# A change to a kernel

A Trainium2 kernel in raw Bass. Each change is traced through the code before it is run; then its result is given, and at the end why.

## The inputs

From the reference program:

~~~python
D_MODEL = 1024
BATCH = 1
SEQ = 256
DEPTH = 1
DEC_BATCH = 8
DEC_SEQ = 8
PAST_LEN = 2048
PAGE_SIZE = 128
D_MIX = D_MODEL
D_CONV = D_MIX // 2
D_HGRN = D_MIX - D_CONV
CONV_WIDTH = 3
CONV_GROUPS = 8
HGRN_EXPAND = 128
HGRN_HEADS = D_HGRN // HGRN_EXPAND
DK = HGRN_EXPAND
DV = D_HGRN // HGRN_HEADS
CHUNK = 64
N_EXPERTS = 32
TOP_K = 4
D_FF = D_MODEL
SWIGLU_LIMIT = 7.0
SWIGLU_ALPHA = 1.702
EPS = 1e-6
D_PROJ = 3 * D_CONV + 4 * D_HGRN
kernel_name = "hybrid_shortconv_hgrn2_moe_step"
_drawn_inputs = setup_inputs
def setup_inputs(seed: int = 0) -> dict:
    key = jax.random.key(seed)
    ks = jax.random.split(key, 24)
    nrm = lambda k, s, sc: jax.random.normal(k, s, jnp.float32) * sc
    return {
        "x_prompt": nrm(ks[0], (BATCH, SEQ, D_MODEL), 1.0),
        "x_sample": nrm(ks[1], (DEC_BATCH, DEC_SEQ, D_MODEL), 1.0),
        "state_conv": nrm(ks[2], (DEPTH, DEC_BATCH, CONV_WIDTH - 1, D_CONV), 1.0),
        "state_hgrn": nrm(ks[3], (DEPTH, DEC_BATCH, HGRN_HEADS, DK, DV), 0.3),
        "lb_logits": nrm(ks[4], (DEPTH + 1, D_HGRN), 0.5),
        "norm_mix_w": 1.0 + nrm(ks[5], (DEPTH, D_MODEL), 0.02),
        "w_in": nrm(ks[6], (DEPTH, D_MODEL, D_PROJ), D_MODEL ** -0.5),
        "conv_w": nrm(ks[7], (DEPTH, CONV_WIDTH, D_CONV), CONV_WIDTH ** -0.5),
        "conv_b": nrm(ks[8], (DEPTH, D_CONV), 0.01),
        "gnorm_w": 1.0 + nrm(ks[9], (DEPTH, D_HGRN), 0.02),
        "w_out": nrm(ks[10], (DEPTH, D_MIX, D_MODEL), D_MIX ** -0.5),
        "norm_ffn_w": 1.0 + nrm(ks[11], (DEPTH, D_MODEL), 0.02),
        "router_w": nrm(ks[12], (DEPTH, D_MODEL, N_EXPERTS), D_MODEL ** -0.5),
        "router_b": nrm(ks[13], (DEPTH, N_EXPERTS), 0.01),
        "w_gate": nrm(ks[14], (DEPTH, N_EXPERTS, D_MODEL, D_FF), D_MODEL ** -0.5),
        "b_gate": nrm(ks[15], (DEPTH, N_EXPERTS, D_FF), 0.01),
        "w_up": nrm(ks[16], (DEPTH, N_EXPERTS, D_MODEL, D_FF), D_MODEL ** -0.5),
        "b_up": nrm(ks[17], (DEPTH, N_EXPERTS, D_FF), 0.01),
        "w_down": nrm(ks[18], (DEPTH, N_EXPERTS, D_FF, D_MODEL), D_FF ** -0.5),
        "b_down": nrm(ks[19], (DEPTH, N_EXPERTS, D_MODEL), 0.01),
        "final_norm_w": 1.0 + nrm(ks[20], (D_MODEL,), 0.02),
    }
def setup_inputs(seed=0):
    import zlib
    import numpy as np
    out = dict(_drawn_inputs(seed))
    spreads = {}
    factors = {'b_gate': 8.0, 'b_up': 22.028, 'b_down': 8.0, 'final_norm_w': 8.622}
    for name, (base, spread) in spreads.items():
        noise = np.random.default_rng([zlib.crc32(name.encode()), seed]).standard_normal(out[name].shape)
        drawn = base * np.exp(spread * noise) if base else spread * noise
        out[name] = __import__('jax').numpy.asarray(drawn.astype(out[name].dtype))
    for name, factor in factors.items():
        out[name] = (out[name] * factor).astype(out[name].dtype)
    return out
~~~

## The kernel

This version passes the check below. Parts that the changes do not touch are left out, as marked.

~~~python
import concourse.bass as bass
from concourse import mybir
from contextlib import ExitStack
def hybrid_shortconv_hgrn2_moe_step(nc, A):
    f32, bf16, u8 = mybir.dt.float32, mybir.dt.bfloat16, mybir.dt.uint8
    i32, u32 = mybir.dt.int32, mybir.dt.uint32
    ALU, ACT, AX = mybir.AluOpType, mybir.ActivationFunctionType, mybir.AxisListType
    D = 1024
    KT = D // 128
    NP, NSEQ, LS = 256, 8, 8
    NT = NP + NSEQ * LS
    TOK = [(0, 128), (128, 128), (256, 64)]
    NH = 4
    E = 32
    SLOTS = 64
    ROUNDS = NT // SLOTS
    HALF = D // 2
    WIDE = [D, D, HALF]
# ... lines 19 to 21 left out
    NR = 16
    W_CHUNK = {"f": (2, 8), "q": (4, 6), "i": (6, 10), "g": (8, 12), "cg": (10, 2), "vc": (12, 4), "bg": (14, 0)}
    L_S0, L_BIAS, L_WOUT, L_EXP = 0, 18, 20, 24
    LPE = 12
    PER_BODY = 4
    BODIES = E // PER_BODY
# ... lines 28 to 33 stand in the diff
    UNITS = ([("f", h) for h in range(NH)] + [("q", h) for h in range(NH)]
             + [("i", c, b) for c in range(2) for b in range(2)] + [("i", 0, 2)] + [("g", h) for h in range(NH)]
             + [("cg", c) for c in range(NH)] + [("vc", c) for c in range(NH)] + [("bg", c) for c in range(NH)])
    UIDX = {u: n for n, u in enumerate(UNITS)}
# ... lines 38 to 43 left out
    for n, u in enumerate(UNITS):
# ... lines 45 to 50 left out
    LAST = [0, 6, 3]
# ... lines 52 to 56 left out
    with ctx:
        def sb(name, shape, dt=f32):
            return ctx.enter_context(nc.sbuf_tensor(name, shape, dt))
        def sem(name):
            return ctx.enter_context(nc.semaphore(name))
        ring = sb("ring", [128, NR, 2048])
        x = sb("x", [128, 2 * D + HALF])
        R1 = sb("R1", [128, 5120])
        R2 = sb("R2", [128, 2560])
        R3 = sb("R3", [128, 4608])
        R4 = sb("R4", [128, 2632])
        def view(region, at, pattern=None, **kw):
            n = 1
            for v in kw.pop("shape"):
                n *= v
            ap = region[:, at:at + n]
            return ap.rearrange(pattern, **kw) if pattern else ap
        xb = [x[:, 0:D], x[:, D:2 * D], x[:, 2 * D:2 * D + HALF]]
        hT = view(R1, 0, "p (k t) -> p k t", shape=(8, NT), k=8)
        qP = view(R1, 2560, "p (h t) -> p h t", shape=(4, NT), h=4)
        kS = view(R1, 3840, "p (h t) -> p h t", shape=(4, NT), h=4)
        vSel = [view(R1, at, "p (b d) -> p b d", shape=(4, 128), b=4) for at in (2560, 3072)]
        h2p = R1[:, 0:4608].bitcast(bf16).rearrange("p (s b d) -> p s b d", s=3, b=3)
        yout = view(R1, 0, "p (b d) -> p b d", shape=(3, D), b=3)
        junk2 = view(R1, 3072, shape=(D,))
        mixT = view(R2, 0, "p (k t) -> p k t", shape=(8, NT), k=8)
# ... lines 83 to 89 stand in the diff
        v = view(R3, 3072, "p (b d) -> p b d", shape=(3, 512), b=3)
        xs = [view(R1, 2560, shape=(D,)), view(R1, 3584, shape=(D,)), view(R2, 0, shape=(HALF,))]
        histRows = view(R3, 3072, shape=(512,))
        maskIn = view(R3, 3584, "p (l t) -> p l t", shape=(NLEV, 128), l=NLEV)
        h2f = view(R3, 0, "p (b d) -> p b d", shape=(2, D), b=2)
        kTok = view(R3, 1280, "p (n d) -> p n d", shape=(10, 128), n=10)
        stP = view(R3, 0, "p (h d) -> p h d", shape=(4, 128), h=4)
        tailT = view(R3, 4096, shape=(512,))
        x2T = view(R3, 3072, "p (k t) -> p k t", shape=(8, 128), k=8)
        ga, gs, gu, gt, xgs, xgT, hidT, yrest, hid = [view(R3, 512 * n, shape=(512,)) for n in range(9)]
        ysb = R1[:, 4608:5120].bitcast(bf16).rearrange("p (s d) -> p s d", s=2)
        ysb = [ysb[:, 0, :], ysb[:, 1, :], R4[:, 2240:2496].bitcast(bf16)]
        cv = view(R4, 0, "p (c t) -> p c t", shape=(4, NT), c=4)
        u = view(R4, 1280, "p (c t) -> p c t", shape=(4, NT + 2 + 2 * NSEQ), c=4)
        junk = view(R4, 0, shape=(D,))
        bias3 = R4[:, 0:1536].bitcast(bf16).rearrange("p (m d) -> p m d", m=3)
        oh = view(R4, 1536, "p (b k e) -> p b k e", shape=(3, TOPK, E), b=3, k=TOPK)
        PT = R4[:, 1920:1920 + NT].bitcast(bf16).rearrange("p (n t) -> p n t", n=2)
        consts = sb("consts", [128, 128 * 4 + 34 + 8 + 8 + 32])
        ident, tri, ones, iota2 = [consts[:, 128 * n:128 * n + 128] for n in range(4)]
# ... lines 110 to 121 left out
        rw = sb("rw", [128, 8, E])
        rb = sb("rb", [128, E])
# ... lines 124 to 130 left out
        st = sb("st", [128, 24])
        f8 = sb("f8", [128, 4, NSEQ])
        lg = sb("lg", [128, 3, E])
# ... lines 134 to 136 left out
        comb = sb("comb", [128, 3, E + 1])
        sel = sb("sel", [128, 3, E], bf16)
        posm = sb("posm", [128, 3, E + 1])
        cmax = sb("cmax", [128, 1])
        roundsT = sb("rounds", [128, 1], i32)
        P = sb("P", [128, 4, 2 * SLOTS], bf16)
        eh = sb("eh", [128, 2, SLOTS], bf16)
        ps = ctx.enter_context(nc.psum_tensor("ps", [128, 8, 512], f32))
# ... lines 145 to 150 stand in the diff
        s0In, biasIn, fnwIn = sem("s0_in"), sem("bias_in"), sem("fnw_in")
        s0Out, stOut, tailOut, yOut = sem("s0_out"), sem("state_out"), sem("tail_out"), sem("y_out")
        parMM, histMM, xTMM, projMM, levMM, oMM = sem("par_mm"), sem("hist_mm"), sem("xT_mm"), sem("proj_mm"), sem("lev_mm"), sem("o_mm")
        s0qMM, s0qOut = sem("s0q_mm"), sem("s0q_out")
        ssMM, kTokMM, stPMM, stSMM, tailMM = sem("ss_mm"), sem("ktok_mm"), sem("stp_mm"), sem("sts_mm"), sem("tail_mm")
        woutMM, x2TMM, lgMM, posMM = sem("wout_mm"), sem("x2T_mm"), sem("lg_mm"), sem("pos_mm")
        wUsed = sem("w_used")
# ... lines 158 to 164 left out
        sigDone, xgOut, gtOut, hidTOut = sem("sig_done"), sem("xg_out"), sem("gt_out"), sem("hidT_out")
# ... lines 166 to 175 left out
        posShift, zeroed, moeDone, finDone, normed = sem("pos_shift"), sem("zeroed"), sem("moe_done"), sem("fin_done"), sem("normed")
        lastMM = sem("last_mm")
        yHigh, yRest, yMid, yLow = sem("y_high"), sem("y_rest"), sem("y_mid"), sem("y_low")
        aloneP, aloneV, aloneT = sem("alone_pool"), sem("alone_dve"), sem("alone_pe")
# ... lines 180 to 186 stand in the diff
        w_out = A["w_out"][0].rearrange("(k p) n -> p k n", p=128)
        w_exp = [A[n][0].rearrange("e (p j) n -> e p (j n)", j=8) for n in ("w_gate", "w_up", "w_down")]
        b_exp = [A[n][0] for n in ("b_gate", "b_up", "b_down")]
        s0 = ring[:, L_S0:L_S0 + 2, :].rearrange("p s (n d) -> p (s n) d", d=128)
        s0v = s0.rearrange("p (b h) d -> p b h d", h=NH)
        biasRaw = ring[:, L_BIAS % NR:L_BIAS % NR + 2, :].rearrange("p s n -> p (s n)")
        def slot_k(L, cols):
            return ring[:, L % NR, :].rearrange("p (k n) -> p k n", n=cols)
# ... lines 195 to 198 left out
        START = 1
        def bank(h):
            return 2 + 2 * (h % 2) + h // 2
        def credit(eng, *sems):
            for s in sems:
                eng.sem_inc(s, START)
        def count_of_rounds(eng):
            return eng.value_load(roundsT[0:1, :], min_val=1, max_val=ROUNDS)
        def further_rounds(eng, one_round, close_round=lambda r: None, rounds=None):
            rounds = count_of_rounds(eng) if rounds is None else rounds
# ... lines 209 to 222 left out
        def _(sp):
            def load_matrix(e, m, s):
                sp.dma_start(ring[:, s:s + 4, :].rearrange("p s n -> p (s n)"), w_exp[m][e]).then_inc(ringIn[s], 16)
            def load_half(e, m, s, half, arrived):
# ... lines 227 to 234 stand in the diff
                sp.dma_start(xb[b], A["x_prompt"][0, t0:t0 + n, :]).then_inc(xIn[b], 16)
            sp.dma_start(ident, A["consts"][:, 0:128]).then_inc(identIn, 16)
            xs_in = A["x_sample"].rearrange("s t d -> (s t) d")
            for half in range(2):
                sp.dma_start(xb[2][64 * half:64 * half + 64], xs_in[:, HALF * half:HALF * half + HALF]).then_inc(xIn[2], 16)
            sp.dma_start(consts[:, 128:], A["consts"][:, 128:]).then_inc(constIn, 16)
# ... lines 241 to 244 left out
            sp.dma_start(s0, A["state_hgrn"][0].rearrange("b h k v -> k (b h) v")).then_inc(s0In, 16)
# ... lines 246 to 248 left out
            sp.wait_ge(projMM, load_done(L_BIAS + 1 - NR))
            for m in range(3):
                for part in range(4):
                    sp.dma_start(biasRaw[32 * part:32 * part + 32, D * m:D * m + D], b_exp[m]).then_inc(biasIn, 16)
            for c in range(4):
                sp.wait_ge(projMM, load_done(L_WOUT + c - NR))
                sp.dma_start(slot_k(L_WOUT + c, D), w_out[:, 2 * c:2 * c + 2, :]).then_inc(ringIn[(L_WOUT + c) % NR], 16)
# ... lines 256 to 277 stand in the diff
                    sp.wait_ge(wUsed, 4 * (i - 4) + 4 + START)
                    load_half(e, m, s, 1, lateIn[s // 4])
            sp.sem_inc(endIn, 16)
            def body(first, it, halves=False, ends=False):
# ... lines 282 to 288 stand in the diff
                            sp.wait_ge(wUsed, used(3))
                            load_quarter(e, m, s, 2, lateIn[s // 4])
                            sp.wait_ge(wUsed, used(4))
                            load_quarter(e, m, s, 3, endIn)
                        else:
                            sp.wait_ge(wUsed, used(4))
                            load_half(e, m, s, 1, lateIn[s // 4])
                    else:
# ... lines 297 to 305 stand in the diff
                body(0, it)
            for n in range(BODIES - FINE, BODIES):
                body(0, n, halves=True, ends=n == BODIES - 1)
            sp.wait_ge(roundsDone, 1)
            def all_loads(r):
                with sp.Fori(0, BODIES) as it:
                    body(r * (LPE * E), it)
            further_rounds(sp, all_loads)
            yp = A["y_prompt"][0].rearrange("(b p) d -> b p d", p=128)
            ys = A["y_sample"].rearrange("s t d -> (s t) d")
            for b in range(2):
                sp.wait_ge(finDone, b + 1)
                sp.dma_start(yp[b], yout[:, b, :]).then_inc(yOut, 16)
            sp.wait_ge(finDone, 3)
            for half in range(2):
                sp.dma_start(ys[:, HALF * half:HALF * half + HALF], yout[64 * half:64 * half + 64, 2, 0:HALF]).then_inc(yOut, 16)
# ... lines 322 to 326 left out
        def _(pool):
            credit(pool, ehDone)
            pool.wait_ge(xIn[2], 32)
            pool.dma_start(rw[:], A["router_w"][0].rearrange("(k p) e -> p k e", p=128)).then_inc(routerIn, 16)
            pool.dma_start(rb[:], A["router_b"][0].partition_broadcast(128)).then_inc(routerIn, 16)
            pool.wait_ge(s0qMM, 2)
            pool.wait_ge(f8Out, 1)
            for h in range(NH):
                pool.tensor_tensor(s0v[:, :, h, :], s0v[:, :, h, :], f8[:, h, :].unsqueeze(2).broadcast_to([128, 8, 128]),
                                   ALU.mult).then_inc(s0Scaled, 1)
            pool.wait_ge(oMM, NH)
            for p in range(2):
                pool.tensor_tensor(vSel[p], v[:, 2, 128 * p:128 * p + 128].unsqueeze(1).broadcast_to([128, 4, 128]),
                                   seqMask[:, 0:4].unsqueeze(2).broadcast_to([128, 4, 128]), ALU.mult).then_inc(vSelDone, 1)
            pool.wait_ge(stSOut, NH)
            pool.dma_start(A["new_hgrn_sample"][0].rearrange("b h k v -> k (b h) v"), s0).then_inc(s0Out, 16)
            for n in range(2):
                pool.wait_ge(unitOut[n], UNITS_OF[n])
            pool.tensor_copy(tail[:, :, 0:2], u[:, :, NP:NP + 2])
# ... lines 346 to 355 stand in the diff
            pool.wait_ge(tailIn, 1)
            def one_round(r):
                pool.wait_ge(ehDone, r * (E + 1) + START)
                pool.wait_ge(wUsed, r * (LPE * E) + START)
                pick(slice(0, 1), 0)
                with pool.Fori(0, BODIES) as it:
                    for j in range(PER_BODY):
                        pool.wait_ge(wUsed, r * (LPE * E) + (it * (LPE * PER_BODY) + LPE * j) + START)
                        pick(bass.ds(it * PER_BODY + (j + 1), 1), (j + 1) % 2)
# ... lines 365 to 368 left out
        def _(act):
            credit(act, sigDone, xgOut, gtOut, hidTOut, yHigh, yMid)
            act.dma_start(parRows[:], A["par_rows"]).then_inc(parIn, 16)
            act.dma_start(histRows[0:16, :], A["state_conv"][0].rearrange("b w c -> (b w) c")).then_inc(histIn, 16)
            act.wait_ge(epsOut, 1)
            act.activation(st[:, 22:23], epsT[:], ACT.Sqrt).then_inc(warm, 1)
            for b in range(3):
# ... lines 376 to 378 left out
                act.activation(junk[:, 0:WIDE[b]], xb[b], ACT.Square, accum_out=st[:, b:b + 1]).then_inc(ssqDone, 1)
                if b < 2:
                    act.wait_ge(ssqDone, b + 1)
                    total = st[:, b:b + 1]
                else:
                    act.wait_ge(foldMM, 1)
                    total = ps[:, 7, 0:1]
                act.activation(st[:, 3 + b:4 + b], total, ACT.Sqrt, bias=epsT[:], scale=1.0 / D).then_inc(rootDone, 1)
            act.dma_start(maskIn, A["lev_mask"]).then_inc(maskInSem, 16)
# ... lines 388 to 435 left out
            act.dma_start(A["new_hgrn_prompt"][0, 0].rearrange("h k v -> k h v"), stP).then_inc(stOut, 16)
# ... lines 437 to 439 left out
            act.activation(b3, biasRaw[:, 0:3 * D], ACT.Copy).then_inc(biasPart, 1)
            act.wait_ge(biasRest, 1)
            act.activation(b3[64:128], biasRaw[64:128, 0:3 * D], ACT.Copy).then_inc(biasPart, 1)
            act.wait_ge(biasRest, 2)
            act.activation(b3[96:128], biasRaw[96:128, 0:3 * D], ACT.Copy).then_inc(biasDone, 1)
            act.wait_ge(stOut, 16)
            def square2(b):
# ... lines 447 to 449 left out
                act.activation(h2f[:, b % 2, 0:WIDE[b]], xb[b], ACT.Square, accum_out=st[:, 9 + b:10 + b]).then_inc(ssq2Done, 1)
            def root2(b):
                if b < 2:
                    act.wait_ge(ssq2Done, b + 1)
                    total = st[:, 9 + b:10 + b]
                else:
                    act.wait_ge(foldMM, 2)
                    total = ps[:, 4, 0:1]
                act.activation(st[:, 12 + b:13 + b], total, ACT.Sqrt, bias=epsT[:], scale=1.0 / D).then_inc(root2Done, 1)
            def part(b, p):
                act.wait_ge(resid if p else normed, b + 1)
                act.activation(h2p[:, p, b, 0:WIDE[b]], h2f[:, b % 2, 0:WIDE[b]], ACT.Copy).then_inc(partDone, 1)
# ... lines 462 to 464 left out
            def bring_table(func, n):
                act.wait_ge(warm, n)
                act.activation(st[:, 22:23], epsT[:], func).then_inc(warm, 1)
# ... lines 468 to 483 left out
            act.dma_start(A["new_conv_prompt"][0, 0], tailT[0:2, :]).then_inc(tailOut, 16)
            act.dma_start(A["new_conv_sample"][0].rearrange("b w c -> (b w) c"), tailT[2:18, :]).then_inc(tailOut, 16)
            def one_round(r):
# ... lines 487 to 491 left out
                def keep_slots(m, scattered, par):
                    act.wait_ge(gtMM, m + 1 + START)
                    act.wait_ge(scatMM, scattered + START)
                    act.activation(PT[:, par, :], ps[:, 5, 0:NT], ACT.Copy).then_inc(gtOut, 1)
# ... lines 496 to 501 left out
                with act.Fori(0, BODIES) as it:
                    for j in range(PER_BODY):
                        e = e0 + (it * PER_BODY + j)
                        m = p0 + (it * PER_BODY + (j + 1))
# ... lines 506 to 510 left out
                        act.wait_ge(wUsed, e * LPE + START)
                        act.activation(hidT, ps[:, 4, :], ACT.Copy).then_inc(hidTOut, 1)
                        keep_slots(m, e * 3 + 3, (j + 1) % 2)
                        act.wait_ge(wUsed, e * LPE + LPE + START)
# ... lines 515 to 522 left out
            for b in range(3):
                act.wait_ge(moeDone, b + 1)
                if b:
                    act.wait_ge(finSq, b)
                act.activation(junk2[:, 0:WIDE[b]], xb[b], ACT.Square, accum_out=st[:, b:b + 1]).then_inc(finSq, 1)
                if b < 2:
                    act.wait_ge(finSq, b + 1)
# ... lines 530 to 536 stand in the diff
            count = {}
            def did(ins, s=step):
                ins.then_inc(s, 1)
                count[s.name] = count.get(s.name, 0) + 1
                return s, count[s.name]
# ... lines 542 to 545 left out
            TT, TS, STT = dve.tensor_tensor, dve.tensor_scalar, dve.scalar_tensor_tensor
# ... lines 547 to 554 left out
            def scale_rows(b):
                dve.wait_ge(rootDone, b + 1)
                need(did(dve.reciprocal(st[:, 6 + b:7 + b], st[:, 3 + b:4 + b])))
                TS(xs[b], xb[b], st[:, 6 + b:7 + b], None, ALU.mult).then_inc(scaleDone, 1)
            LB, CW, CB, GN, NM, NF, NG = 0, 8, 20, 24, 28, 36, 44
            def norm_columns(b):
                t0, n = TOK[b]
                dve.wait_ge(xTMM, b + 1)
                if b < 2:
                    TT(hT[:, :, t0:t0 + n], ps[:, 2 + 2 * b:4 + 2 * b, :].rearrange("p a (k t) -> p (a k) t", t=128),
                       par[:, NM:NM + 8].unsqueeze(2).broadcast_to([128, 8, n]), ALU.mult).then_inc(hTOut, 1)
# ... lines 566 to 706 left out
            TT(biasRaw[64:128, 0:3 * D], biasRaw[64:128, 0:3 * D], b3[64:128], ALU.subtract).then_inc(biasRest, 1)
            dve.wait_ge(biasPart, 2)
            dve.wait_ge(biasRest, 1)
            TT(biasRaw[96:128, 0:3 * D], biasRaw[96:128, 0:3 * D], b3[96:128], ALU.subtract).then_inc(biasRest, 1)
            WB = [0, 2, 4]
            def add_mixer(b):
                dve.wait_ge(woutMM, b + 1)
                mixed = ps[:, WB[b]:WB[b] + 2, :].rearrange("p a n -> p (a n)") if b < 2 else ps[:, WB[b], :]
                TT(xb[b], xb[b], mixed, ALU.add).then_inc(x2Done, 1)
# ... lines 716 to 724 left out
            def norm_rows(b):
# ... lines 726 to 728 left out
                TS(h2f[:, b % 2, 0:WIDE[b]], xb[b], st[:, 15 + b:16 + b], None, ALU.mult).then_inc(normed, 1)
            def remainder(b, p):
                hf = h2f[:, b % 2, 0:WIDE[b]]
                dve.wait_ge(partDone, 2 * b + 1 + p)
                if p == 0:
                    dve.wait_ge(normed, b + 1)
                    TT(hf, hf, h2p[:, 0, b, 0:WIDE[b]], ALU.subtract).then_inc(resid, 1)
                else:
                    dve.wait_ge(resid, b + 1)
                    TT(h2p[:, 2, b, 0:WIDE[b]], hf, h2p[:, 1, b, 0:WIDE[b]], ALU.subtract).then_inc(h2Parts, 1)
# ... lines 739 to 799 left out
            def one_round(r):
# ... lines 801 to 815 left out
                def add_rows(m0, e, par):
                    dve.wait_ge(gatesDone, m0 + START)
                    for b in range(3):
# ... lines 819 to 821 left out
                        STT(xb[b], rows, gates[:, par, b:b + 1], xb[b], ALU.mult, ALU.add).then_inc(accDone, 1)
# ... lines 823 to 848 left out
                with dve.Fori(0, BODIES) as it:
                    for j in range(PER_BODY):
                        e = e0 + (it * PER_BODY + j)
                        m = p0 + (it * PER_BODY + (j + 1))
                        prepare(m, bass.ds(it * PER_BODY + (j + 1), 1))
                        add_rows(p0 + (it * PER_BODY + j), e, (j + 1) % 2)
                        dve.wait_ge(wUsed, e * LPE + 4 + START)
# ... lines 856 to 859 left out
                        dve.wait_ge(wUsed, e * LPE + 8 + START)
# ... lines 861 to 864 left out
                        STT(hid, gu, 1.0, gt, ALU.add, ALU.mult).then_inc(hidDone, 1)
                        dve.wait_ge(accDone, e * 3 + 3 + START)
                        keep_gates(m, bass.ds(it * PER_BODY + (j + 1), 1), (j + 1) % 2)
                        gathered(m)
                        split_rows(e)
                dve.wait_ge(prep, p0 + (E + 1) + START)
                dve.sem_inc(aloneV, 1)
                TS(posm[:], posm[:], -float(SLOTS), None, ALU.add).then_inc(posShift, 1)
                dve.wait_ge(accDone, (e0 + E) * 3 + START)
                dve.wait_ge(xgTOut, (r + 1) * (E + 1) + START)
                dve.sem_inc(aloneV, 1)
# ... lines 876 to 891 stand in the diff
        def _(pe):
            MM, TR = pe.matmul, pe.transpose
            credit(pe, wUsed, xgMM, gtMM, xgTMM, hidTMM, scatMM)
            def keep_busy(n):
                for _ in range(n):
                    MM(ps[:, 1, :], busy[:, 0:128], busy[:, 128:640], start=True, stop=True)
# ... lines 898 to 903 left out
            def sum_halves(column, out):
                for half in range(2):
                    ins = MM(out[64 * half:64 * half + 64], fold[:], column, start=True, stop=True)
                return ins
            for b in range(3):
                if b == 2:
                    pe.wait_ge(ssqDone, 3)
                    pe.wait_ge(foldOut, 1)
                    sum_halves(st[:, 2:3], ps[:, 7, 0:1]).then_inc(foldMM, 1)
                    keep_busy(1)
                pe.wait_ge(scaleDone, b + 1)
                for k in range(WIDE[b] // 128):
# ... lines 916 to 925 left out
            for item in SCHED:
                kind = item[0]
                if item in UIDX:
# ... lines 929 to 932 left out
                    if kind == "i":
# ... lines 934 to 936 left out
                        pe.wait_ge(ringIn[L % NR], ring_value(L))
# ... lines 938 to 945 left out
                    else:
                        L, half = l0 + item[1] // 2, item[1] % 2
                        pe.wait_ge(ringIn[L % NR], ring_value(L))
# ... lines 949 to 1014 left out
                elif kind == "ss":
# ... lines 1016 to 1019 left out
                    MM(ps[:, 6 + h % 2, 0:NT], ones, sc[:, h, 0:NT], start=True, stop=True).then_inc(ssMM, 1)
# ... lines 1021 to 1032 left out
                elif kind == "stp":
                    pe.wait_ge(kTokOut, 1)
                    pe.wait_ge(mixDone, NH)
                    for h in range(NH):
                        for b in range(2):
                            ins = MM(ps[:, 6, 128 * h:128 * h + 128], kTok[:, 2 * h + b, :], v[:, b, 128 * h:128 * h + 128],
                                     start=(b == 0), stop=(b == 1))
                    ins.then_inc(stPMM, 1)
                elif kind == "sts":
# ... lines 1042 to 1045 left out
                    for n in range(4):
                        rows = slice(32 * n, 32 * n + 32)
                        ins = MM(ps[:, 2 + n, :], kTok[rows, 8 + p, :], vSel[p][rows].rearrange("p b d -> p (b d)"),
# ... lines 1049 to 1055 left out
            def wout(b, k_tiles):
                t0, n = TOK[b]
                for k in k_tiles:
                    L = L_WOUT + k // 2
                    w = slot_k(L, D)[:, k % 2, :]
                    if b == 0 and k % 2 == 0:
                        pe.wait_ge(ringIn[L % NR], ring_value(L))
# ... lines 1063 to 1068 stand in the diff
                pe.wait_ge(x2Done, b + 1)
                if b:
                    pe.wait_ge(x2TOut, b)
                for k in range(WIDE[b] // 128):
                    ins = TR(ps[:, 6 + k // 4, 128 * (k % 4):128 * (k % 4) + 128], xb[b][:, 128 * k:128 * k + 128], ident)
                ins.then_inc(x2TMM, 1)
            def logits(b):
                t0, n = TOK[b]
                pe.wait_ge(x2TOut, b + 1)
                pe.wait_ge(rwOut, 1)
                for k in range(KT):
                    for at in range(0, 128, n):
                        ins = MM(ps[at:at + n, LGB[b], E * b:E * b + E], x2T[:, k, 0:n], rw[:, k, :], start=(k == 0), stop=(k == KT - 1))
                ins.then_inc(lgMM, 1)
            def positions(b):
# ... lines 1084 to 1087 left out
                for a in range(b):
                    MM(ps[:, 5, 128 + E * b:128 + E * b + E], onesb[:], sel[:, a, :], start=(a == 0), stop=False)
                for at in range(0, 128, n):
                    ins = MM(ps[at:at + n, 5, 128 + E * b:128 + E * b + E], trib[0:n, 0:n], sel[0:n, b, :], start=(b == 0), stop=True)
                if b == 2:
                    for a, (_, na) in enumerate(TOK):
                        ins = MM(ps[:, 5, 256:256 + E], onesb[0:na, :], sel[0:na, a, :], start=(a == 0), stop=(a == 2))
# ... lines 1095 to 1099 left out
            def gather_block(b):
                pe.wait_ge(h2Parts, b + 1)
                for part in range(3):
                    for half in range(2):
                        to = ps[64 * half:64 * half + 64, 3, :]
# ... lines 1105 to 1136 left out
            sum_halves(st[:, 11:12], ps[:, 4, 0:1]).then_inc(foldMM, 1)
# ... lines 1138 to 1144 left out
            def one_round(r):
# ... lines 1146 to 1153 left out
                def turn_gates(m):
                    pe.wait_ge(roundsDone, 1)
                    pe.wait_ge(prep, m + 1 + START)
                    pe.wait_ge(gtOut, m + START)
                    for b, (t0, n) in enumerate(TOK):
                        ins = MM(ps[:, 5, t0:t0 + n], P[0:n, b, :], identb[0:n, 0:n], start=True, stop=True)
# ... lines 1160 to 1165 left out
                def scatter(b, e, par):
                    t0, n = TOK[b]
                    pe.wait_ge(accDone, e * 3 + b + START)
                    if n == 64:
                        pe.sem_inc(aloneT, 1)
                    for part in range(3):
                        for half in range(2):
                            to = ps[:, 6 + half, :] if b < 2 else ps[64 * half:64 * half + 64, 6, :]
                            ins = MM(to, PT[64 * half:64 * half + 64, par, t0:t0 + n],
                                     ysb[part][64 * half:64 * half + 64, :], start=(part == 0), stop=(part == 2))
                    ins.then_inc(scatMM, 1)
                def product(mat, bank, lhs, e, it, j, between=(), operand=None):
                    shape, cols = (in_fours, half_of) if mat < 2 else (lambda ap: ap, lambda ap, half: ap[:, 512 * half:512 * half + 512])
                    for half in range(2):
                        MM(shape(ps[64 * half:64 * half + 64, bank, :]), eh[:, j % 2, :], cols(bias3[:, mat, :], half),
                           start=True, stop=False)
                    if operand:
                        pe.wait_ge(*operand)
                    for k in range(KT):
                        n = LPE * j + 4 * mat + k // 2
                        s = (L_EXP + n) % NR
                        i = 3 * j + mat
                        if k == 0:
                            pe.wait_ge(ringIn[s], (r * BODIES + it) * (16 * PER_BODY * LPE // NR) + ring_value(L_EXP + n))
                        if k == 4:
                            pe.wait_ge(lateIn[s // 4], (r * BODIES + it) * (16 * MPB // 4) + 16 * (i // 4) + 16)
                        if k in (2, 6) and i == FIRST:
# ... lines 1193 to 1199 stand in the diff
                        if k % 2:
                            ins.then_inc(wUsed, 1)
                            if k // 2 < len(between):
                                between[k // 2]()
# ... lines 1204 to 1214 left out
                with pe.Fori(0, BODIES) as it:
                    for j in range(PER_BODY):
                        e = e0 + (it * PER_BODY + j)
                        m0 = p0 + (it * PER_BODY + j)
                        m = p0 + (it * PER_BODY + (j + 1))
                        def scatter_before(b, e=e, m0=m0, j=j):
                            if b == 0:
                                pe.wait_ge(yLow, e + START)
                                pe.wait_ge(yMid, e + START)
                                pe.wait_ge(gtOut, m0 + START)
# ... lines 1225 to 1228 left out
                        product(0, 0, half_c(xgT), e, it, j, [lambda: None] + [lambda b=b: scatter_before(b) for b in range(3)])
                        pe.wait_ge(uDone, e + START)
                        product(1, 1, half_c(xgT), e, it, j)
                        gather(m)
                        pe.wait_ge(hidDone, e + 1 + START)
                        pe.wait_ge(hidTOut, e + START)
# ... lines 1235 to 1240 left out
                        product(2, 2, half_c(hidT), e, it, j, operand=(hidTOut, e + 1 + START))
            def close_round(r):
                p0, e0 = r * (E + 1), r * E
                pe.wait_ge(yMid, e0 + E + START)
                pe.wait_ge(yLow, e0 + E + START)
                pe.wait_ge(accDone, (e0 + E) * 3 + START)
# ... lines 1247 to 1252 stand in the diff
            pe.wait_ge(accDone, E * 3 + START)
            pe.wait_ge(xgTOut, (E + 1) + START)
            pe.wait_ge(gtOut, (E + 1) + START)
            for part, ready in enumerate((yHigh, yMid, yLow)):
                pe.wait_ge(ready, E + START)
                for b, (t0, n) in enumerate(TOK):
                    for half in range(2):
                        to = ps[:, LAST[b] + half, :] if b < 2 else ps[64 * half:64 * half + 64, LAST[b], :]
                        ins = MM(to, PT[64 * half:64 * half + 64, 1, t0:t0 + n],
# ... lines 1262 to 1269 stand in the diff
_OUT = [("y_prompt", (1, 256, 1024)), ("y_sample", (8, 8, 1024)), ("new_conv_prompt", (1, 1, 2, 512)),
        ("new_hgrn_prompt", (1, 1, 4, 128, 128)), ("new_conv_sample", (1, 8, 2, 512)),
        ("new_hgrn_sample", (1, 8, 4, 128, 128))]
def _constants():
# ... lines 1274 to 1277 left out
    parts = [np.eye(128), p[:, None] < p[None], np.ones((128, 128)), np.broadcast_to(slots, (128, 128)), pick,
# ... lines 1279 to 1296 left out
    for n, shape in _OUT:
# ... lines 1298 to 1301 left out
~~~

## The check

Each version is built for the chip and then run in the instruction-level simulator with its race detector on. The run must end, and the outputs must be finite and agree with the reference within bounds. A version can fail by a data race, a semaphore race, a deadlock, NaN or inf, wrong values, a read of memory that it has not written, or a refusal by the build. The simulator fills memory that was never written with NaN and refuses most reads of bytes that still belong to an earlier tile.

## Change 1, to the kernel above

~~~diff
--- before.py
+++ after.py
@@ -28,6 +28,7 @@
     MPB = 3 * PER_BODY
     FINE = 2
     FIRST = 4
+    WOUT_MATRIX = 3
     def ring_value(L):
         special = (L_S0, L_S0 + 1, L_S0 + NR, L_S0 + NR + 1, L_BIAS, L_BIAS + 1)
         return 16 * sum(1 for q in range(L % NR, L + 1, NR) if q not in special)
@@ -83,7 +84,8 @@
         fdec = view(R2, 0, "p (h t) -> p h t", shape=(4, NT), h=4)
         q = view(R2, 1280, "p (h t) -> p h t", shape=(4, NT), h=4)
         s0qS = view(R2, 1280, "p (a d) -> p a d", shape=(2, 128), a=2)
-        fnw = [view(R2, 0, shape=(D,)), view(R2, 0, shape=(D,)), view(R2, D, shape=(HALF,))]
+        extra = view(R2, 0, shape=(2 * D,))
+        fnwRow = view(R2, 2 * D, shape=(HALF,))
         g = view(R3, 0, "p (h t) -> p h t", shape=(4, NT), h=4)
         sc = view(R3, 1280, "p (h t) -> p h t", shape=(4, 448), h=4)
         busy = R3[:, 1280:1600].bitcast(bf16)
@@ -145,6 +147,7 @@
         ringIn = [sem(f"ring_in{s}") for s in range(NR)]
         lateIn = [sem(f"late_in{g}") for g in range(4)]
         endIn = sem("end_in")
+        earlyIn, woutUsed = sem("early_in"), sem("wout_used")
         startIn = [sem(f"start_in{n}") for n in range(2)]
         xIn = [sem(f"x_in{b}") for b in range(3)]
         constIn, maskInSem, parIn, routerIn, histIn = sem("const_in"), sem("mask_in"), sem("par_in"), sem("router_in"), sem("hist_in")
@@ -180,7 +183,7 @@
         warm = sem("warm")
         busyOut = sem("busy_out")
         identIn, foldOut, foldMM, finFoldMM, earlyP = sem("ident_in"), sem("fold_out"), sem("fold_mm"), sem("fin_fold_mm"), sem("early_p")
-        rwOut = sem("rw_out")
+        rwOut, fnwMM = sem("rw_out"), sem("fnw_mm")
         vSelDone, s0Scaled, tailIn, biasDone, biasPart, biasRest, ehDone = (sem("vsel_done"), sem("s0_scaled"), sem("tail_in"),
                                                                   sem("bias_done"), sem("bias_part"), sem("bias_rest"), sem("eh_done"))
         w_in = A["w_in"][0].rearrange("(k p) n -> p k n", p=128)
@@ -227,8 +230,14 @@
                 at = 2 * half
                 sp.dma_start(ring[:, s + at:s + at + 2, :].rearrange("p s n -> p (s n)"),
                              w_exp[m][e, :, 4 * D * half:4 * D * half + 4 * D]).then_inc(arrived, 16)
-            def load_quarter(e, m, s, n, arrived):
-                sp.dma_start(ring[:, s + n, :], w_exp[m][e, :, 2 * D * n:2 * D * n + 2 * D]).then_inc(arrived, 16)
+            def load_quarter(e, m, s, n, arrived, at=None):
+                to = ring[:, s + (n if at is None else at), :]
+                sp.dma_start(to, w_exp[m][e, :, 2 * D * n:2 * D * n + 2 * D]).then_inc(arrived, 16)
+            def load_extra(e, m, arrived):
+                sp.dma_start(extra, w_exp[m][e, :, 0:2 * D]).then_inc(arrived, 16)
+            def load_rest(e, m, s, n0, n, arrived):
+                sp.dma_start(ring[:, s + n0 - 1:s + n0 - 1 + n, :].rearrange("p s n -> p (s n)"),
+                             w_exp[m][e, :, 2 * D * n0:2 * D * (n0 + n)]).then_inc(arrived, 16)
             def load_in(L, col):
                 sp.dma_start(slot_k(L, 256), w_in[:, :, 256 * col:256 * col + 256]).then_inc(ringIn[L % NR], 16)
             for b, (t0, n) in enumerate(TOK[:2]):
@@ -256,22 +265,27 @@
             for i in range(MPB):
                 L = L_EXP + 4 * i
                 s, e, m = L % NR, i // 3, i % 3
-                if i < 4:
+                if i == WOUT_MATRIX:
+                    for n in range(4):
+                        sp.wait_ge(*((woutUsed, n + 1) if n < 3 else (woutMM, 3)))
+                        load_quarter(e, m, s, n, ringIn[s] if n == 3 else earlyIn)
+                    sp.sem_inc(lateIn[s // 4], 16)
+                elif i < 4:
                     for before in range(L - NR, L - NR + 4):
                         if before in (L_S0 + NR, L_S0 + NR + 1):
                             sp.wait_ge(s0Out, 16)
                         elif before in (L_BIAS, L_BIAS + 1):
                             sp.wait_ge(biasDone, 1)
-                        elif before < NR:
+                        else:
                             sp.wait_ge(projMM, load_done(before))
-                        else:
-                            sp.wait_ge(woutMM, 3)
                     load_matrix(e, m, s)
                     sp.sem_inc(lateIn[s // 4], 16)
                 elif i == FIRST:
-                    for n, arrived in enumerate((ringIn[s], startIn[0], lateIn[s // 4], startIn[1])):
+                    sp.wait_ge(woutMM, 3)
+                    load_extra(e, m, ringIn[s])
+                    for n, arrived in enumerate((startIn[0], lateIn[s // 4], startIn[1])):
                         sp.wait_ge(wUsed, n + 1 + START)
-                        load_quarter(e, m, s, n, arrived)
+                        load_quarter(e, m, s, n + 1, arrived, n)
                 else:
                     sp.wait_ge(wUsed, 4 * (i - 4) + 2 + START)
                     load_half(e, m, s, 0, ringIn[s])
@@ -282,7 +296,19 @@
                 for i in range(MPB):
                     s, e, m = (L_EXP + 4 * i) % NR, it * PER_BODY + i // 3, i % 3
                     used = lambda n: (first + 4 * (i - 4) + n) + it * (LPE * PER_BODY) + START
-                    if halves:
+                    if i == FIRST:
+                        load_extra(e, m, ringIn[s])
+                        if halves:
+                            sp.wait_ge(wUsed, used(1))
+                            load_rest(e, m, s, 1, 1, startIn[0])
+                            sp.wait_ge(wUsed, used(3))
+                            load_rest(e, m, s, 2, 2, lateIn[s // 4])
+                        else:
+                            sp.wait_ge(wUsed, used(3))
+                            load_rest(e, m, s, 1, 3, startIn[0])
+                            sp.sem_inc(lateIn[s // 4], 16)
+                        sp.sem_inc(startIn[1], 16)
+                    elif halves:
                         sp.wait_ge(wUsed, used(2))
                         load_half(e, m, s, 0, ringIn[s])
                         if ends and i == MPB - 1:
@@ -297,9 +323,6 @@
                         sp.wait_ge(wUsed, used(4))
                         load_matrix(e, m, s)
                         sp.sem_inc(lateIn[s // 4], 16)
-                    if i == FIRST:
-                        for arrived in startIn:
-                            sp.sem_inc(arrived, 16)
                 if not ends:
                     sp.sem_inc(endIn, 16)
             with sp.Fori(1, BODIES - FINE) as it:
@@ -346,10 +369,9 @@
             pool.tensor_copy(tail[:, :, 2:18].rearrange("p c (s w) -> p c s w", w=2),
                              u[:, :, NP + 2:].rearrange("p c (s w) -> p c s w", w=10)[:, :, :, 8:10]).then_inc(tailIn, 1)
             pool.wait_ge(woutMM, 3)
-            pool.dma_start(fnw[0], A["final_norm_w"].partition_broadcast(128)).then_inc(fnwIn, 16)
             for half in range(2):
                 w = A["final_norm_w"][HALF * half:HALF * half + HALF]
-                pool.dma_start(fnw[2][64 * half:64 * half + 64], w.partition_broadcast(64)).then_inc(fnwIn, 16)
+                pool.dma_start(fnwRow[32 * half:32 * half + 1, :], w.unsqueeze(0)).then_inc(fnwIn, 16)
             def pick(value, par):
                 pool.sem_inc(aloneP, 1)
                 pool.tensor_copy(eh[:, par, :], expCol[:, value].broadcast_to([128, SLOTS])).then_inc(ehDone, 1)
@@ -530,7 +552,7 @@
                     total = st[:, b:b + 1]
                 else:
                     act.wait_ge(finFoldMM, 1)
-                    total = ps[:, 5, 0:1]
+                    total = ps[:, 7, 0:1]
                 act.activation(st[:, 3 + b:4 + b], total, ACT.Sqrt, bias=epsT[:], scale=1.0 / D).then_inc(finRoot, 1)
         @block.vector
         def _(dve):
@@ -876,16 +898,17 @@
             rounds = []
             one_round(0)
             further_rounds(dve, one_round, rounds=rounds[0])
-            dve.wait_ge(fnwIn, 48)
             def final_scale(b):
                 dve.wait_ge(finRoot, b + 1)
                 need(did(dve.reciprocal(st[:, 6 + b:7 + b], st[:, 3 + b:4 + b])))
-                STT(yout[:, b, 0:WIDE[b]], xb[b], st[:, 6 + b:7 + b], fnw[b], ALU.mult, ALU.mult).then_inc(finDone, 1)
+                weight = ps[:, 4:6, :].rearrange("p a n -> p (a n)") if b < 2 else ps[:, 2, :]
+                STT(yout[:, b, 0:WIDE[b]], xb[b], st[:, 6 + b:7 + b], weight, ALU.mult, ALU.mult).then_inc(finDone, 1)
             for b in range(3):
                 dve.wait_ge(lastMM, b + 1)
                 rows = ps[:, LAST[b]:LAST[b] + 2, :].rearrange("p a n -> p (a n)") if b < 2 else ps[:, LAST[b], :]
                 STT(xb[b], rows, gates[:, 1, b:b + 1], xb[b], ALU.mult, ALU.add).then_inc(moeDone, 1)
             dve.wait_ge(moeDone, 3)
+            dve.wait_ge(fnwMM, 1)
             for b in range(3):
                 final_scale(b)
         @block.tensor
@@ -1063,6 +1086,8 @@
                     for half in range(2):
                         dst = ps[0:n, 2 * b + half, :] if b < 2 else ps[64 * half:64 * half + 64, 4, :]
                         ins = MM(dst, mixT[:, k, t0:t0 + n], w[:, 512 * half:512 * half + 512], start=(k == 0), stop=(k == KT - 1))
+                    if b == 2 and k in (1, 3, 5):
+                        ins.then_inc(woutUsed, 1)
                 if k == KT - 1:
                     ins.then_inc(woutMM, 1)
             def turn_x2(b):
@@ -1193,7 +1218,8 @@
                             pe.wait_ge(startIn[k // 4], (r * BODIES + it) * 16 + 16)
                         if k == 6 and i == MPB - 1:
                             pe.wait_ge(endIn, (r * BODIES + it) * 16 + 16)
-                        w = ring[:, s, D * (k % 2):D * (k % 2) + D]
+                        home = ring[:, s, :] if i != FIRST else extra if k < 2 else ring[:, (s - 1) % NR, :]
+                        w = home[:, D * (k % 2):D * (k % 2) + D]
                         for half in range(2):
                             ins = MM(shape(ps[64 * half:64 * half + 64, bank, :]), lhs(k), cols(w, half),
                                      start=False, stop=(k == KT - 1))
@@ -1247,6 +1273,7 @@
                 pe.wait_ge(xgTOut, p0 + (E + 1) + START)
                 pe.wait_ge(gtOut, p0 + (E + 1) + START)
                 pe.sem_inc(aloneT, 1)
+            pe.wait_ge(earlyIn, 48)
             one_round(0)
             pe.wait_ge(roundsDone, 1)
             further_rounds(pe, one_round, close_round)
@@ -1262,8 +1289,17 @@
                                  ysb[part][64 * half:64 * half + 64, :], start=(part == 0), stop=(part == 2))
                     if part == 2:
                         ins.then_inc(lastMM, 1)
+            pe.wait_ge(fnwIn, 32)
+            pe.wait_ge(hidTOut, E + START)
+            pe.wait_ge(gtOut, (E + 1) + START)
+            for half in range(2):
+                row = fnwRow[32 * half:32 * half + 1, :]
+                one = ones[32 * half:32 * half + 1, :]
+                MM(ps[:, 4 + half, :], one, row, start=True, stop=True)
+                ins = MM(ps[64 * half:64 * half + 64, 2, :], one[:, 0:64], row, start=True, stop=True)
+            ins.then_inc(fnwMM, 1)
             pe.wait_ge(finSq, 3)
-            sum_halves(st[:, 2:3], ps[:, 5, 0:1]).then_inc(finFoldMM, 1)
+            sum_halves(st[:, 2:3], ps[:, 7, 0:1]).then_inc(finFoldMM, 1)
 _IN = ["x_prompt", "x_sample", "state_conv", "state_hgrn", "w_in", "w_out", "router_w", "router_b", "w_gate", "b_gate",
        "w_up", "b_up", "w_down", "b_down", "final_norm_w"]
 _ROWS = ["lb_logits", "conv_w", "conv_b", "gnorm_w", "norm_mix_w", "norm_ffn_w"]
~~~

### Trace

**1. The diff, hunk by hunk.**
- `WOUT_MATRIX = 3` is added.
- In R2, `extra` takes columns 0 to 2047 and `fnwRow` takes 2048 to 2559. The three `fnw` views go.
- Semaphores `earlyIn`, `woutUsed` and `fnwMM` are added.
- `load_quarter` gains `at`; `load_extra` and `load_rest` are new.
- Initial loads: matrix 3 goes in quarters behind `woutUsed`. Matrix 4 sends quarter 0 to `extra` on `ringIn[s]`, and quarters 1 to 3 to slots s, s+1, s+2.
- Body: `i == FIRST` gets its own branch, and the old trailing `startIn` increments go.
- pool: two one-row DMAs replace the broadcasts on `fnwIn`.
- The ACT fold total moves from bank 5 to bank 7.
- DVE: the weight is read from PSUM banks 4, 5 and 2 behind `fnwMM`.
- PE: `woutUsed` increments, a new `home`, a wait on `earlyIn`, the broadcast matmuls, and the fold into bank 7.

**2. R2 layout.** `extra` holds 2·1024 floats and the row 512, so the 2560 columns of R2 are filled exactly. `mixT` is 8·320 = 2560 columns over the same bytes. Its last printed reader is `wout`. SP has `sp.wait_ge(woutMM, 3)` before the first `load_extra`, and pool has the same wait before `fnwRow`. These writes are ordered after those reads.

**3. Matrix 3.** L = 36 and s = 4, so it uses slots 4 to 7, where `w_out` L = 20 to 23 lay. Quarter n waits for `woutUsed` n+1, raised at b = 2 and k = 1, 3, 5; the last waits for `woutMM` 3. Matmuls complete in program order, so if blocks 0 and 1 read those k tiles first, the slot is free. The calls to `wout` are left out. Three DMAs give `earlyIn` 48, and PE waits for 48, the full sum. `ringIn[4]` gets quarter 3 only, which makes 48 = `ring_value(36)`. No cycle appears: these loads depend on the output projection, not on the experts.

**4. Matrix 4 addresses.** L = 40 and s = 8. Quarter 1 goes to slot 8, quarter 2 to slot 9, quarter 3 to slot 10. On PE, i = 4 means j = 1, mat = 1. At k = 4, n = 12+4+2 = 18, s = 42 mod 16 = 10, and `ring[:, (s - 1) % NR, :]` is slot 9. Reader and writer agree. `load_rest(…,1,1)` fills 8, `(…,2,2)` fills 9 and 10, and `(…,1,3)` fills 8 to 10.

The predecessor matrix 0 frees slot 8+n at use n+1. Initial waits 1, 2 and 3 match, as do `used(1)` and `used(3)` in the body.

**5. Reuse of `extra` in the body.** No wait is written at `load_extra`. The preceding i = 3 in the non-halved branch waits for `used(4)` = first + 48·it + START, that is, all of the previous body. The halved i = 3 ends on the same value. The old quarter 0 was used long before, so its bytes are free.

**6. Which semaphore does `load_extra` raise?** It is `ringIn[8]`, the one raised by matrix 0's load. Does anything show that matrix 0 has arrived, and that PE has passed its wait, before the extra is issued?

In the old code quarter 0 of matrix 4 waited for `wUsed` 1+START. That use follows PE's wait on `ringIn[8]` for matrix 0, so the two increments were separated. In the new initial code SP waits for `woutMM, 3` and then issues `load_extra(e, m, ringIn[s])`.

`ring_value(24)` counts L = 8 and 24, so PE waits for 32 before matrix 0. `ring_value(40)` is 48. The projection load leaves 16. Matrix 0's DMA brings 32, and the extra can be in flight beside it. PE's wait for 32 lies in `one_round(0)`, after `woutMM`, and no printed line puts it before the extra. Unless another wait shows first that matrix 0's load has landed, either DMA's increments can fill the wait.

The Trainium skill's DMA page says that two DMAs in flight sharing one semaphore let a wait pass before the first has landed. It also says that DMAs on one issuing queue do not complete in FIFO order. Being issued later on SP therefore does not close this.

**7. Same question in the loop.** With it = 1, i = 0 loads at `used(4)` = 48−16+4 = 36 plus START. The extra follows at 48 plus START. PE has then finished body 0 but need not have passed matrix 0's wait in body 1. The overlap recurs there on every trip, the last two halved ones included.

**8. Matrix 8, successor of matrix 4 in slots 8 to 11.** The initial path keeps `sp.wait_ge(wUsed, 4 * (i - 4) + 2 + START)`, which is 18 plus START. It then runs `load_half(…, 0, …)` into slots 8 and 9. Matrix 4's uses are 17 to 20. After 18, quarters 0 and 1 are done, in `extra` and slot 8. Quarter 2 is in slot 9 and is read at k = 4 and 5, before use 19. Formerly quarter 1 lay in slot 9, so 18 sufficed. Now the write of slot 9 and that read are unordered: a data race, later than step 6. The halved body has the same `used(2)`. The middle bodies use `used(4)` and are safe.

**9. Other counts.** `lateIn[2]` gets 16 at i = 0, 4 and 8 per body. For i = 4 it comes after use 3 of matrix 0, past that matrix's k = 4 wait. `startIn[0]` and `startIn[1]` each get 16 per body, following the previous body's uses. These agree with PE's formulas.

**10. Final norm.** The row DMAs put 512 floats at partitions 0 and 32, and `fnwIn` reaches 32. The K = 1 matmuls take `one` and `row` from the same partition. N is 512, one bank. Bank 2's halves go to partitions 0 to 63 and 64 to 127, matching block 2's layout. LAST = [0, 6, 3] uses banks 0, 1, 6, 7 and 3, so 4, 5 and 2 are apart from it. PE waits for `hidTOut` and `gtOut` before overwriting 4 and 5. Bank 2's last reader is not fully printed. Bank 7 is rewritten after `finSq` 3, which follows `moeDone`, so block 1's rows have been read. DVE's STT has only one PSUM tensor.

**11. Weighing.** Two faults follow from printed lines. The first met is likely the shared `ringIn[8]`: PE's wait for matrix 0 comes before any use of matrix 4, and the extra's increment is not ordered with it. The slot 9 overwrite comes some eight matrices into the loading. The forecast is a semaphore race on `ringIn[8]`; if the detector were to treat DMAs of one queue as ordered, the data race on slot 9 would be reported instead.

Verdict before the run: it fails with a semaphore race (chance of passing: 5 in 100).

### Result

The version failed with a data race.

~~~text
RaceCondition: Single-core race (core 0)
WRITE(ring) without proper synchronization with prior op READ(ring) which is PE instruction #749, but this WRITE is only synchronized with PE instructions through #748. The current op is SDMA packets on HWDGE queue of SP (qSPDynamicHW) engines 0,1,2,3,4,5,6,7,8,9,10,11,12,13,14,15 (#54 on engine 0).
Prior Instruction I-3502 :  PE Matmult wait:S[late_in2]>=R[PE_tmp_3280] out=[dt.float32@ps_set+512:[[4096, 64], [1, 512]]] in=[dt.float32@ring_set+18432:[[32768, 128], [8, 128], [1, 4]], dt.float32@R3_set+2624:[[4608, 128], [1, 64]]] start_tensor_calc=False stop_tensor_calc=False tile_size=(128, 64) tile_position=(0, 0) 
Current Instruction I-143 :  SP DMACopy wait:S[w_used]>=19 out=[dt.float32@ring_set+16384:[[32768, 128], [1, 4096]]] in=[dt.float32@in_w_down_set+2097152:[[8192, 128], [1, 4096]]] queue=qSPDynamicHW mode=Copy oob_is_err=True cce_op=AluOpType.bypass single_packet=False ant_dge_precooked=True  update:S[ring_in8]+=16
~~~

## Trying a fix

Step 8: matrix 8's `load_half` into slots 8 and 9 waits for 19, while PE #749 reads slot 9 (18432) at k = 4. It needs use 3, in the halved body too. Step 6's shared `ringIn[8]` also needs mending: `extra` moves to `startIn[0]`, quarter 1 to `ringIn[8]`.

~~~diff
--- before.py
+++ after.py
@@ -283,10 +283,10 @@
                 elif i == FIRST:
                     sp.wait_ge(woutMM, 3)
-                    load_extra(e, m, ringIn[s])
-                    for n, arrived in enumerate((startIn[0], lateIn[s // 4], startIn[1])):
+                    load_extra(e, m, startIn[0])
+                    for n, arrived in enumerate((ringIn[s], lateIn[s // 4], startIn[1])):
                         sp.wait_ge(wUsed, n + 1 + START)
                         load_quarter(e, m, s, n + 1, arrived, n)
                 else:
-                    sp.wait_ge(wUsed, 4 * (i - 4) + 2 + START)
+                    sp.wait_ge(wUsed, 4 * (i - 4) + (3 if i == FIRST + 4 else 2) + START)
                     load_half(e, m, s, 0, ringIn[s])
                     sp.wait_ge(wUsed, 4 * (i - 4) + 4 + START)
@@ -298,17 +298,17 @@
                     used = lambda n: (first + 4 * (i - 4) + n) + it * (LPE * PER_BODY) + START
                     if i == FIRST:
-                        load_extra(e, m, ringIn[s])
+                        load_extra(e, m, startIn[0])
                         if halves:
                             sp.wait_ge(wUsed, used(1))
-                            load_rest(e, m, s, 1, 1, startIn[0])
+                            load_rest(e, m, s, 1, 1, ringIn[s])
                             sp.wait_ge(wUsed, used(3))
                             load_rest(e, m, s, 2, 2, lateIn[s // 4])
                         else:
                             sp.wait_ge(wUsed, used(3))
-                            load_rest(e, m, s, 1, 3, startIn[0])
+                            load_rest(e, m, s, 1, 3, ringIn[s])
                             sp.sem_inc(lateIn[s // 4], 16)
                         sp.sem_inc(startIn[1], 16)
                     elif halves:
-                        sp.wait_ge(wUsed, used(2))
+                        sp.wait_ge(wUsed, used(3 if i == FIRST + 4 else 2))
                         load_half(e, m, s, 0, ringIn[s])
                         if ends and i == MPB - 1:
@@ -1215,5 +1215,5 @@
                         if k == 4:
                             pe.wait_ge(lateIn[s // 4], (r * BODIES + it) * (16 * MPB // 4) + 16 * (i // 4) + 16)
-                        if k in (2, 6) and i == FIRST:
+                        if k in (0, 6) and i == FIRST:
                             pe.wait_ge(startIn[k // 4], (r * BODIES + it) * 16 + 16)
                         if k == 6 and i == MPB - 1:
~~~

Use 3 of matrix 4 follows its slot 9 reads, so both early halves become ordered. `ringIn[8]` now rises only after use 1 or 3 of matrix 0, and `startIn[0]` only after the previous body; each keeps 48 and 16 per body. PE waits for both at k = 0, and neither load depends on matrix 4, so no cycle appears. Left-out readers of bank 2 could still hide a fault in the final norm. Chance of passing: 84 in 100.

The patched version passed the check.

The run confirms that the check passes; the version was not run on a chip. Use 3 closes slot 9 in both paths. The `startIn[0]` exchange, tested by no run alone, adds more order than needed: quarter 1 now raises `ringIn[s]`, which PE awaits at k = 0, so matrix 4 cannot start before quarter 1 has landed, nor in middle bodies before quarters 1 to 3 have. "`ringIn[8]` now rises only after use 1 or 3" is false: matrix 0's own load raises it earlier. "`startIn[0]` only after the previous body" holds for the bodies alone: in the initial loads the extra follows `woutMM` 3.

## Why change 1 failed

The deciding rule is that bytes which another engine reads may be overwritten by a DMA only once a wait shows that their last reader has completed; it rests on the code's `wUsed` count and on the message. Before the change the wait for two uses was itself the protection, because the bytes it released were quarters 0 and 1. A chip could be harmed: nothing holds the DMA back while matmuls still read those weights. Not run.

The trace in hindsight. Step 8 found this very race, with the right wait, slot and use number. Step 11 misranked it, forecasting a semaphore race on `ringIn[8]` from step 6. It assumed that the checker would object to `load_extra(e, m, ringIn[s])` in flight beside matrix 0's load. The reported matmul lies beyond PE's wait for matrix 0, and no message came there; nothing shown says why the checker was silent. Nothing orders increments across engines, and the Trainium skill's DMA page warns of such sharing, so step 7's case in the loop remains a chip hazard, not run. The patched version removes it: the extra raises `startIn[0]`, and matrix 4 raises `ringIn[s]` only behind `wUsed` 1+START in the initial loads and `used(1)` or `used(3)` in the bodies, with PE waiting for both at k = 0. No printed line settled the checker's view; step 8's arithmetic needed no such assumption and deserved first rank.

Step 9 is also wrong for the initial path: quarter 2's `lateIn` DMA waits `n + 1` = 2 uses, not 3. It is harmless to matrix 0, whose threshold of 16 SP's own `sem_inc` posts earlier.

To carry over. When a change moves a matrix's pieces to other ring slots, recompute for each later load into those slots which use count now frees them. Rank an overwrite proved by such arithmetic above a fault that depends on how the checker orders DMAs of one queue.
